# Second feed-forward input projection: gate and up tiles 5 to 17 computed with seven half-size products, with activations kept whole and split into high and low parts later

A Trainium2 kernel in Tile, reviewed for correctness before it was run.

## The reference

~~~python
import math
import jax, jax.numpy as jnp
from jax import lax
import numpy as np
D_MODEL = 1024
BATCH = 1
SEQ = 512
DEPTH = 1
CHUNK = 64
Q_BLOCK = 128
EPS = 1e-6
D_FF = 2816
N_MOD = 9
GDN_HEADS = 4
GDN_DK = 128
GDN_DV = 128
CONV_K = 4
MLA_HEADS = 4
MLA_NOPE = 128
MLA_ROPE = 64
MLA_V = 128
MLA_Q_LORA = 384
MLA_KV_LORA = 256
ROPE_BASE = 10000.0
GDN_WIDTH = GDN_HEADS * GDN_DV
MLA_WIDTH = MLA_HEADS * MLA_V
MIX_WIDTH = GDN_WIDTH + MLA_WIDTH
IN_SPLITS = (GDN_HEADS * GDN_DK,
             GDN_HEADS * GDN_DK,
             GDN_WIDTH,
             GDN_WIDTH,
             GDN_HEADS,
             GDN_HEADS,
             MLA_Q_LORA,
             MLA_KV_LORA,
             MLA_ROPE)
N_IN = sum(IN_SPLITS)
IN_OFFSETS = tuple(int(o) for o in np.cumsum(IN_SPLITS)[:-1])
kernel_name = "hybrid_gdn_mla_macaron_adaln_block"
def _rms(x, w=None):
    xf = x.astype(jnp.float32)
    y = xf * lax.rsqrt(jnp.mean(xf * xf, axis=-1, keepdims=True) + EPS)
    if w is not None:
        y = y * w.astype(jnp.float32)
    return y.astype(x.dtype)
def _l2n(x):
    return x * lax.rsqrt(jnp.sum(x * x, axis=-1, keepdims=True) + EPS)
def _modulate(x, shift, scale):
    return _rms(x) * (1.0 + scale[:, None, :]) + shift[:, None, :]
def _swiglu(h, w_in, w_out):
    gate, up = jnp.split(h @ w_in, 2, axis=-1)
    return (jax.nn.silu(gate) * up) @ w_out
def _rope(x, cos, sin):
    x1, x2 = jnp.split(x, 2, axis=-1)
    return jnp.concatenate([x1 * cos - x2 * sin, x2 * cos + x1 * sin], axis=-1)
def _causal_conv(x, w):
    return lax.conv_general_dilated(
        x, w[:, None, :].astype(x.dtype), window_strides=(1,),
        padding=[(CONV_K - 1, 0)], dimension_numbers=("NWC", "WIO", "NWC"),
        feature_group_count=x.shape[-1])
def _gated_delta_rule(q, k, v, g, beta):
    B, S, H, _ = q.shape
    nc = S // CHUNK
    def to_chunks(t):
        return t.reshape(B, nc, CHUNK, H, t.shape[-1]).transpose(0, 3, 1, 2, 4)
    q, k, v = to_chunks(q), to_chunks(k), to_chunks(v)
    g = g.reshape(B, nc, CHUNK, H).transpose(0, 3, 1, 2)
    beta = beta.reshape(B, nc, CHUNK, H).transpose(0, 3, 1, 2)
    G = jnp.cumsum(g, axis=-1)
    idx = jnp.arange(CHUNK)
    incl = idx[:, None] >= idx[None, :]
    strict = idx[:, None] > idx[None, :]
    decay = jnp.exp(jnp.where(incl, G[..., :, None] - G[..., None, :], -jnp.inf))
    kk = jnp.einsum('bhncd,bhnsd->bhncs', k, k)
    A = jnp.where(strict, beta[..., :, None] * kk * decay, 0.0)
    M = A + jnp.eye(CHUNK, dtype=A.dtype)
    rhs = jnp.concatenate([v * beta[..., None], k * (beta * jnp.exp(G))[..., None]], axis=-1)
    W = lax.linalg.triangular_solve(M, rhs, left_side=True, lower=True, unit_diagonal=True)
    u, wk = W[..., :GDN_DV], W[..., GDN_DV:]
    qk = jnp.einsum('bhncd,bhnsd->bhncs', q, k) * decay
    q_dec = q * jnp.exp(G)[..., None]
    k_dec = k * jnp.exp(G[..., -1:] - G)[..., None]
    g_last = jnp.exp(G[..., -1])
    xs = tuple(jnp.moveaxis(t, 2, 0) for t in (u, wk, q_dec, k_dec, qk, g_last))
    def step(state, inp):
        u_c, wk_c, qd_c, kd_c, qk_c, gl_c = inp
        v_new = u_c - jnp.einsum('bhck,bhkv->bhcv', wk_c, state)
        o_c = jnp.einsum('bhck,bhkv->bhcv', qd_c, state) + jnp.einsum('bhcs,bhsv->bhcv', qk_c, v_new)
        state = state * gl_c[..., None, None] + jnp.einsum('bhck,bhcv->bhkv', kd_c, v_new)
        return state, o_c
    s0 = jnp.zeros((B, H, GDN_DK, GDN_DV), jnp.float32)
    _, o = lax.scan(step, s0, xs)
    return o.transpose(1, 0, 3, 2, 4).reshape(B, S, H, GDN_DV)
def _hybrid_mixer(h, cos, sin, w_in, gdn_conv_w, gdn_a_log, gdn_dt_bias, gdn_norm_w,
                  mla_q_norm_w, mla_w_uq, mla_kv_norm_w, mla_w_ukv,
                  qkn_q_nope, qkn_q_rope, qkn_k_nope, qkn_k_rope, mla_out_norm_w, w_out):
    B, S, _ = h.shape
    nb = S // Q_BLOCK
    proj = h @ w_in
    gq, gk, gv, gz, ga, gb, cq, ckv, kr = jnp.split(proj, IN_OFFSETS, axis=-1)
    qkv = jax.nn.silu(_causal_conv(jnp.concatenate([gq, gk, gv], axis=-1), gdn_conv_w))
    q_a = qkv[..., :GDN_HEADS * GDN_DK].reshape(B, S, GDN_HEADS, GDN_DK).astype(jnp.float32)
    k_a = qkv[..., GDN_HEADS * GDN_DK:2 * GDN_HEADS * GDN_DK].reshape(B, S, GDN_HEADS, GDN_DK).astype(jnp.float32)
    v_a = qkv[..., 2 * GDN_HEADS * GDN_DK:].reshape(B, S, GDN_HEADS, GDN_DV).astype(jnp.float32)
    q_a = _l2n(q_a) * (GDN_DK ** -0.5)
    k_a = _l2n(k_a)
    beta = jax.nn.sigmoid(gb.astype(jnp.float32))
    g = -jnp.exp(gdn_a_log.astype(jnp.float32)) * jax.nn.softplus(
        ga.astype(jnp.float32) + gdn_dt_bias.astype(jnp.float32))
    o_a = _gated_delta_rule(q_a, k_a, v_a, g, beta).astype(h.dtype)
    o_a = _rms(o_a, gdn_norm_w) * jax.nn.silu(gz.reshape(B, S, GDN_HEADS, GDN_DV))
    qf = (_rms(cq, mla_q_norm_w) @ mla_w_uq).reshape(B, S, MLA_HEADS, MLA_NOPE + MLA_ROPE)
    kvf = (_rms(ckv, mla_kv_norm_w) @ mla_w_ukv).reshape(B, S, MLA_HEADS, MLA_NOPE + MLA_V)
    q_nope, q_rope = qf[..., :MLA_NOPE], qf[..., MLA_NOPE:]
    k_nope, v_b = kvf[..., :MLA_NOPE], kvf[..., MLA_NOPE:]
    scale = (MLA_NOPE + MLA_ROPE) ** -0.5
    q_nope = _rms(q_nope, qkn_q_nope) * scale
    q_rope = _rope(_rms(q_rope, qkn_q_rope), cos[:, :, None], sin[:, :, None]) * scale
    k_nope = _rms(k_nope, qkn_k_nope)
    k_rope = _rope(_rms(kr, qkn_k_rope), cos, sin)
    k_chunk = jnp.arange(S) // CHUNK
    q_chunk_b = k_chunk.reshape(nb, Q_BLOCK)
    qn_b = q_nope.reshape(B, nb, Q_BLOCK, MLA_HEADS, MLA_NOPE).transpose(1, 0, 2, 3, 4)
    qr_b = q_rope.reshape(B, nb, Q_BLOCK, MLA_HEADS, MLA_ROPE).transpose(1, 0, 2, 3, 4)
    def attend(blk):
        qn, qr, qc = blk
        s = (jnp.einsum('bqhd,bkhd->bhqk', qn, k_nope)
             + jnp.einsum('bqhd,bkd->bhqk', qr, k_rope)).astype(jnp.float32)
        s = jnp.where(qc[:, None] >= k_chunk[None, :], s, -jnp.inf)
        p = jax.nn.softmax(s, axis=-1).astype(v_b.dtype)
        return jnp.einsum('bhqk,bkhd->bqhd', p, v_b)
    o_b = lax.map(attend, (qn_b, qr_b, q_chunk_b))
    o_b = o_b.transpose(1, 0, 2, 3, 4).reshape(B, S, MLA_HEADS, MLA_V)
    o_b = _rms(o_b, mla_out_norm_w)
    mixed = jnp.concatenate([o_a.reshape(B, S, GDN_WIDTH), o_b.reshape(B, S, MLA_WIDTH)], axis=-1)
    return mixed @ w_out
def setup_inputs(seed: int = 0) -> dict:
    key = jax.random.key(seed)
    ks = jax.random.split(key, 32)
    f32 = jnp.float32
    L = DEPTH
    def nrm(k, shape, fan_in, mult=1.0):
        return jax.random.normal(k, shape, f32) * (mult * fan_in ** -0.5)
    def gain(k, shape):
        return 1.0 + 0.02 * jax.random.normal(k, shape, f32)
    x = jax.random.normal(ks[0], (BATCH, SEQ, D_MODEL), f32)
    c = jax.random.normal(ks[1], (BATCH, D_MODEL), f32)
    offset = jax.random.randint(ks[2], (BATCH, 1), 0, 4096, dtype=jnp.int32)
    positions = (offset + jnp.arange(SEQ, dtype=jnp.int32)[None, :]).astype(jnp.int32)
    dt = jnp.exp(jax.random.uniform(ks[10], (L, GDN_HEADS), f32, math.log(1e-3), math.log(1e-1)))
    return {
        "x": x,
        "c": c,
        "positions": positions,
        "w_ada": nrm(ks[3], (L, D_MODEL, N_MOD * D_MODEL), D_MODEL, 0.5),
        "b_ada": 0.02 * jax.random.normal(ks[4], (L, N_MOD * D_MODEL), f32),
        "ffn1_w_in": nrm(ks[5], (L, D_MODEL, 2 * D_FF), D_MODEL),
        "ffn1_w_out": nrm(ks[6], (L, D_FF, D_MODEL), D_FF),
        "w_in": nrm(ks[7], (L, D_MODEL, N_IN), D_MODEL),
        "gdn_conv_w": nrm(ks[8], (L, CONV_K, 3 * GDN_WIDTH), CONV_K),
        "gdn_a_log": jnp.log(jax.random.uniform(ks[9], (L, GDN_HEADS), f32, 1.0, 16.0)),
        "gdn_dt_bias": dt + jnp.log(-jnp.expm1(-dt)),
        "gdn_norm_w": gain(ks[11], (L, GDN_DV)),
        "mla_q_norm_w": gain(ks[12], (L, MLA_Q_LORA)),
        "mla_w_uq": nrm(ks[13], (L, MLA_Q_LORA, MLA_HEADS * (MLA_NOPE + MLA_ROPE)), MLA_Q_LORA),
        "mla_kv_norm_w": gain(ks[14], (L, MLA_KV_LORA)),
        "mla_w_ukv": nrm(ks[15], (L, MLA_KV_LORA, MLA_HEADS * (MLA_NOPE + MLA_V)), MLA_KV_LORA),
        "qkn_q_nope": gain(ks[16], (L, MLA_NOPE)),
        "qkn_q_rope": gain(ks[17], (L, MLA_ROPE)),
        "qkn_k_nope": gain(ks[18], (L, MLA_NOPE)),
        "qkn_k_rope": gain(ks[19], (L, MLA_ROPE)),
        "mla_out_norm_w": gain(ks[20], (L, MLA_V)),
        "w_out": nrm(ks[21], (L, MIX_WIDTH, D_MODEL), MIX_WIDTH),
        "ffn2_w_in": nrm(ks[22], (L, D_MODEL, 2 * D_FF), D_MODEL),
        "ffn2_w_out": nrm(ks[23], (L, D_FF, D_MODEL), D_FF),
    }
def reference(x, c, positions, w_ada, b_ada, ffn1_w_in, ffn1_w_out, w_in, gdn_conv_w,
              gdn_a_log, gdn_dt_bias, gdn_norm_w, mla_q_norm_w, mla_w_uq, mla_kv_norm_w,
              mla_w_ukv, qkn_q_nope, qkn_q_rope, qkn_k_nope, qkn_k_rope, mla_out_norm_w,
              w_out, ffn2_w_in, ffn2_w_out):
    half = MLA_ROPE // 2
    inv_freq = ROPE_BASE ** (-jnp.arange(half, dtype=jnp.float32) / half)
    ang = positions.astype(jnp.float32)[..., None] * inv_freq
    cos = jnp.cos(ang).astype(x.dtype)
    sin = jnp.sin(ang).astype(x.dtype)
    sc = jax.nn.silu(c)
    for l in range(DEPTH):
        mod = sc @ w_ada[l] + b_ada[l]
        sh1, s1, g1, sh2, s2, g2, sh3, s3, g3 = jnp.split(mod, N_MOD, axis=-1)
        h = _modulate(x, sh1, s1)
        x = x + 0.5 * g1[:, None, :] * _swiglu(h, ffn1_w_in[l], ffn1_w_out[l])
        h = _modulate(x, sh2, s2)
        y = _hybrid_mixer(h, cos, sin, w_in[l], gdn_conv_w[l], gdn_a_log[l], gdn_dt_bias[l],
                          gdn_norm_w[l], mla_q_norm_w[l], mla_w_uq[l], mla_kv_norm_w[l],
                          mla_w_ukv[l], qkn_q_nope[l], qkn_q_rope[l], qkn_k_nope[l],
                          qkn_k_rope[l], mla_out_norm_w[l], w_out[l])
        x = x + g2[:, None, :] * y
        h = _modulate(x, sh3, s3)
        x = x + 0.5 * g3[:, None, :] * _swiglu(h, ffn2_w_in[l], ffn2_w_out[l])
    return x
_drawn_inputs = setup_inputs
def setup_inputs(seed=0):
    import zlib
    import numpy as np
    out = dict(_drawn_inputs(seed))
    spreads = {}
    factors = {'gdn_a_log': 2.994,
     'gdn_norm_w': 8.0,
     'mla_q_norm_w': 8.0,
     'mla_kv_norm_w': 8.0,
     'qkn_q_nope': 8.0,
     'qkn_q_rope': 8.0,
     'qkn_k_nope': 8.0,
     'qkn_k_rope': 8.0,
     'mla_out_norm_w': 8.0}
    for name, (base, spread) in spreads.items():
        noise = np.random.default_rng([zlib.crc32(name.encode()), seed]).standard_normal(out[name].shape)
        drawn = base * np.exp(spread * noise) if base else spread * noise
        out[name] = __import__('jax').numpy.asarray(drawn.astype(out[name].dtype))
    for name, factor in factors.items():
        out[name] = (out[name] * factor).astype(out[name].dtype)
    return out
~~~

## The kernel before

This version passed the check below.

Parts that the change does not touch are left out, as marked.

~~~python
import math
from contextlib import contextmanager
import numpy as np
import concourse.bass as bass
import concourse.tile as tile
from concourse import mybir
from concourse.masks import make_identity
from concourse._compat import with_exitstack
F32 = mybir.dt.float32
F32R = mybir.dt.float32r
BF16 = mybir.dt.bfloat16
I32 = mybir.dt.int32
AF = mybir.ActivationFunctionType
ALU = mybir.AluOpType
AX = mybir.AxisListType
P = 128
NT = 512
D = 1024
KT = D // P
NB = NT // P
DFF = 2816
FT = DFF // P
EPS = 1e-6
HALF = NT // 2
KPARTS = ((0, 8), (8, 8), (16, 6))
def drain(*gens):
    gens = list(gens)
    while gens:
        for g in list(gens):
            if next(g, "end") == "end":
                gens.remove(g)
class Side:
    def __init__(self, wide=1):
        self.todo, self.open, self.wide, self.at = [], [], wide, 0
    def add(self, *gens):
        self.todo.extend(gens)
    def step(self, n=1):
        for _ in range(n):
            while len(self.open) < self.wide and self.todo:
                self.open.append(self.todo.pop(0))
            if not self.open:
                return
            self.at %= len(self.open)
            if next(self.open[self.at], "end") == "end":
                self.open.pop(self.at)
            else:
                self.at += 1
    def flush(self):
        while self.open or self.todo:
            self.step()
class Rates:
    def __init__(self, sides, rates):
        self.sides, self.rates, self.at = sides, rates, 0
    def step(self, n=1):
        self.at += n
        for side, r in zip(self.sides, self.rates):
            side.step(int(self.at * r + .01) - int((self.at - n) * r + .01))
class Halves:
    def __init__(self):
# ... lines 60 to 62 left out
class Block:
    def __init__(self, ctx, tc, ins, out):
        self.ctx, self.tc, self.nc, self.ins, self.out = ctx, tc, tc.nc, ins, out
        self.cp = ctx.enter_context(tc.tile_pool(name="cp", bufs=1))
        self.sp = ctx.enter_context(tc.tile_pool(name="sp", bufs=4))
        self.wp = ctx.enter_context(tc.tile_pool(name="wp", bufs=4))
        self.slots = ctx.enter_context(tc.tile_pool(name="slots", bufs=56))
        self.late = None
        self.psa = ctx.enter_context(tc.tile_pool(name="psa", bufs=3, space=bass.MemoryType.PSUM))
        self.psb = ctx.enter_context(tc.tile_pool(name="psb", bufs=5, space=bass.MemoryType.PSUM))
        self.n = 0
        self.mod = {}
        self.specs, self.raws, self.ready = [], [], []
        self.tabled = None
    def name(self, s):
        self.n += 1
        return f"{s}{self.n}"
    def slot(self, dt=F32, s="s", late=False):
        pool = self.slots if not (late and self.late) else self.late
        return pool.tile([P, NT], dt, tag="slot", name=self.name(s))
    def const(self, shape, dt=F32, s="c"):
        n = self.name(s)
        return self.cp.tile(shape, dt, tag=n, name=n)
    def small(self, w, s="m", bufs=4):
        return self.sp.tile([P, w], F32, tag=f"{s}{w}", name=self.name(s), bufs=bufs)
    def acc(self):
        return self.psa.tile([P, NT], F32, tag="a", name=self.name("pa"))
    def aux(self):
        return self.psb.tile([P, NT], F32, tag="b", name=self.name("pb"))
    def load(self, dst, src):
        return self.nc.sync.dma_start(dst, src)
    @contextmanager
    def traced(self):
        every = self.nc.cur_bb.bb.instructions
        last, found = every[-1], []
        yield found
        found += every[next(k for k in reversed(range(len(every))) if every[k] is last) + 1:]
    def follow(self, ins, name):
        self.tc.add_manual_dep(ins, name, mybir.DependencyInfo(
# ... lines 102 to 112 left out
    def matmuls_in_order(self, after=None):
# ... lines 114 to 116 left out
        for i in block:
            if i.engine == mybir.EngineType.PE and i.name not in self.loose:
                if after:
                    self.follow(i, after)
# ... lines 121 to 137 left out
    def rsqrt(self, v, n, y=None, t=None):
        nc = self.nc
        y = self.small(n, "ry", bufs=6) if y is None else y
        if n <= 8:
            nc.gpsimd.tensor_tensor(out=y, in0=v, in1=self.mhalf[:, :n], op=ALU.pow)
            return y
        t = self.small(n, "rt") if t is None else t
        nc.vector.tensor_scalar(out=t.bitcast(I32), in0=v.bitcast(I32), scalar1=1, scalar2=None,
                                op0=ALU.logical_shift_right)
        nc.vector.tensor_scalar(out=y.bitcast(I32), in0=t.bitcast(I32), scalar1=-1.0, scalar2=1597463007.0,
                                op0=ALU.mult, op1=ALU.add)
        for _ in range(3):
            nc.vector.tensor_tensor(out=t, in0=y, in1=y, op=ALU.mult)
            nc.vector.scalar_tensor_tensor(out=t, in0=t, scalar=-0.5, in1=v, op0=ALU.mult, op1=ALU.mult)
            nc.vector.scalar_tensor_tensor(out=y, in0=t, scalar=1.5, in1=y, op0=ALU.add, op1=ALU.mult)
        return y
    def split_w(self, raw, hi, lo):
        self.nc.scalar.copy(hi, raw)
        self.nc.vector.tensor_tensor(out=lo, in0=raw, in1=hi.bitcast(F32), op=ALU.subtract)
    def w_tiles(self):
        t = lambda dt, tag: self.wp.tile([P, 8, P], dt, tag=tag, name=self.name(tag))
        return t(F32, "wr"), t(F32R, "wh"), t(F32R, "wl")
    def halved(self, raw, kts=8):
        t = lambda tag: self.wp.tile([P, 8, P], F32R, tag=tag, name=self.name(tag))
        hi, lo = t("wh"), t("wl")
        self.split_w(raw[:, :kts, :], hi[:, :kts, :], lo[:, :kts, :])
        return hi, lo
    def raw_tile(self):
        return self.wp.tile([P, 8, P], F32, tag="wr", name=self.name("wr"))
    def unit(self, src, kts=8):
        raw = self.raw_tile()
        self.load(raw[:, :kts, :], src.rearrange("(k p) f -> p k f", p=P))
        return lambda: self.halved(raw, kts)
    def unit_wide(self, src):
        raw = self.raw_tile()
        self.load(raw.rearrange("p (k e) f -> p k (e f)", k=4), src.rearrange("(k p) f -> p k f", p=P))
        half = lambda w, e: w.rearrange("p (k e) f -> p k e f", k=4)[:, :, e, :]
        def both():
            hi, lo = self.halved(raw)
            return [(half(hi, e), half(lo, e)) for e in range(2)]
        return both
    def unit_slots(self, src):
        raws = [self.slot(s="fr") for _ in range(2)]
        for j, raw in enumerate(raws):
            self.load(raw.rearrange("p (k f) -> p k f", k=4), src[j * NT:(j + 1) * NT].rearrange("(k p) f -> p k f", p=P))
        def parts():
            hi, lo = Halves(), Halves()
            for raw in raws:
                h, l = self.split(raw, "f")
                hi.tiles.append(h)
                lo.tiles.append(l)
                if len(hi.tiles) == 2:
                    self.firsts.append((hi, lo))
                yield
        return parts()
    def unit_krab(self):
        w = self.ins["w_in"][0]
        raw = self.raw_tile()
        self.nc.gpsimd.memset(raw[:, :, 72:], 0.0)
        self.load(raw[:, :, 0:64], w[:, 2696:2760].rearrange("(k p) f -> p k f", p=P))
        self.load(raw[:, :, 64:72], w[:, 2048:2056].rearrange("(k p) f -> p k f", p=P))
        return lambda: self.halved(raw)
    def plan_units(self):
        ins = self.ins
        cols = lambda w, c: self.specs.append(lambda: self.unit(w[:, c:c + P]))
        def ffn(w1, w2, first, ts):
            for f in range(first, FT):
                cols(w1, f * P)
                cols(w1, DFF + f * P)
            for t in ts:
                for k0, n in KPARTS:
                    self.specs.append(lambda k0=k0, n=n, t=t: self.unit(w2[k0 * P:(k0 + n) * P, t * P:(t + 1) * P], n))
        ffn(ins["ffn1_w_in"][0], ins["ffn1_w_out"][0], 3, range(KT))
        w = ins["w_in"][0]
        for c in (2056, 2184, 2312, 2440, 2568):
            cols(w, c)
        self.specs.append(self.unit_krab)
        for c0 in (512, 0, 1024, 1536):
            for h in range(4):
                cols(w, c0 + h * P)
        for r in (4, 0):
            for t in range(0, KT, 2):
                self.specs.append(lambda r=r, t=t: self.unit_wide(ins["w_out"][0][r * P:(r + 4) * P, t * P:(t + 2) * P]))
        ffn(ins["ffn2_w_in"][0], ins["ffn2_w_out"][0], 0, range(KT))
        first = len(self.specs) - 2 * FT - len(KPARTS) * KT
        del self.specs[first:first + 3]
    def preload(self, n):
        while len(self.raws) < n and self.specs:
            self.raws.append(self.specs.pop(0)())
    def prefetch(self, n):
        while len(self.ready) < n and (self.raws or self.specs):
            self.preload(1)
            self.ready.append(self.raws.pop(0)())
    def next_unit(self, ahead=1):
        self.prefetch(1 + ahead)
        return self.ready.pop(0)
    def mm3(self, out, wh, wl, xh, xl, start, stop):
        mm = self.nc.tensor.matmul
        mm(out, wh, xh, start=start, stop=False)
        mm(out, wh, xl, start=False, stop=False)
        mm(out, wl, xh, start=False, stop=stop)
    def dense(self, p, unit, xs, ts=slice(0, NT), k0=0, k1=KT, last=KT - 1, off=0):
        hi, lo = unit
        for k in range(k0, k1):
            xh, xl = xs[k + off]
            self.mm3(p[:, ts], hi[:, k, :], lo[:, k, :], xh[:, ts], xl[:, ts], k + off == 0, k + off == last)
    def setup(self):
        nc, ins = self.nc, self.ins
        self.vecs = self.slot(s="vecs")[:, :P]
        self.load(self.vecs[72:80, :], ins["c"].rearrange("o (t p) -> (o t) p", p=P))
        self.load(self.vecs[0:72, :], ins["b_ada"].rearrange("o (t p) -> (o t) p", p=P))
        xd = ins["x"][0]
        self.xtok = [[self.slot(s="xt") for _ in range(2)] for _ in range(NB)]
        for b in range(NB):
            for j in range(2):
                self.load(self.xtok[b][j], xd[b * P:(b + 1) * P, j * NT:(j + 1) * NT])
        self.ident = self.const([P, P], s="ident")
        make_identity(nc, self.ident)
# ... lines 256 to 258 left out
        nc.gpsimd.memset(self.mhalf, -0.5)
        nc.scalar.activation(self.small(1, "warm"), self.ones[:, 0:1], AF.Silu)
    def phase0(self):
        nc = self.nc
        xall = self.const([P, KT, NT], s="xT")
        self.xT = [xall[:, t, :] for t in range(KT)]
        ss = self.const([P, 2 * NB], s="ss")
        loads = [self.phase0_load(0), self.phase0_load(1)]
        pv = self.aux()
        nc.tensor.transpose(pv[:, :80], self.vecs[:80, :], self.ident[:80, :80])
        self.sc = self.const([P, 8], s="sc")
        nc.scalar.activation(self.sc, pv[:, 72:80], AF.Silu)
        self.vT = self.const([P, 72], s="vT")
        nc.vector.tensor_copy(self.vT, pv[:, :72])
        self.sel4 = self.const([P, 1], s="sel4")
        nc.vector.tensor_reduce(out=self.sel4, in_=self.ident[:, 0:P:32], axis=AX.X, op=ALU.add)
        def raw(b, j):
            pt = self.aux()
            for t in range(4):
# ... lines 278 to 282 left out
        for i in (2, 0, 1, 3):
            raw(*tiles[i])
        v = self.small(NB, "v")
        nc.vector.tensor_reduce(out=v, in_=ss.rearrange("p (b j) -> p b j", j=2), axis=AX.X, op=ALU.add)
        r = self.rms_cols(v, NB, D)
        for i in (4, 5, 6):
            raw(*tiles[i])
        self.c1, self.c2 = self.const([P, KT], s="sh"), self.const([P, KT], s="s1")
        self.new_h()
        def columns(kt, sg, pg):
            k = slice(kt, kt + 1)
            for m in range(2):
                nc.tensor.matmul(pg[:, 256 + m:257 + m], sg[:, m * P:m * P + P], self.sel4, start=True, stop=True)
            nc.vector.tensor_tensor(out=self.c1[:, k], in0=pg[:, 256:257], in1=self.vT[:, k], op=ALU.add)
            nc.vector.scalar_tensor_tensor(out=self.c2[:, k], in0=pg[:, 257:258], scalar=1.0, in1=self.vT[:, 8 + kt:9 + kt],
                                           op0=ALU.add, op1=ALU.add)
        def weights(kt):
            raw, hi, lo = loads[kt][1]
            self.split_w(raw[:, :6, :], hi[:, :6, :], lo[:, :6, :])
            return hi, lo
        xn = self.slot(s="xn")
        for b in range(NB):
# ... lines 305 to 307 left out
        cols = self.phase0_cols(0, loads[0][0])
        raw0, wh, wl = (x[:, :6, :] for x in loads[0][1])
        w = wh, wl
        nc.scalar.copy(wh, raw0)
        pt = self.aux()
        for b in range(NB):
# ... lines 314 to 319 left out
        nc.vector.tensor_scalar(out=m, in0=t, scalar1=self.c2[:, 0:1], scalar2=self.c1[:, 0:1], op0=ALU.mult, op1=ALU.add)
        nc.vector.tensor_tensor(out=hl, in0=m, in1=hh.bitcast(F32), op=ALU.subtract)
        nc.vector.tensor_tensor(out=wl, in0=raw0, in1=wh.bitcast(F32), op=ALU.subtract)
        raw(*tiles[7])
        pu = [self.acc() for _ in range(3)] + [self.aux() for _ in range(3)]
        for kt in range(KT):
            (hi, lo), (xh, xl) = w, self.h[kt]
            more = kt + 1 < KT
            if kt + 2 < KT:
                loads.append(self.phase0_load(kt + 2))
            if kt == 0:
                for j in range(6):
                    nc.tensor.matmul(pu[j], hi[:, j, :], xh, start=True, stop=False)
                rb = self.slot(s="rb")
                nc.scalar.copy(rb, self.spread_diag(dg, NB))
            for j in range(6):
                if j == 0 and more:
                    cols = self.phase0_cols(kt + 1, loads[kt + 1][0])
                    if kt > 0:
                        w = weights(kt + 1)
                if j == 2 and more:
                    columns(kt + 1, *cols)
                    self.modulate([kt + 1], slice(0, NT), rb, self.c2, self.c1)
                    if kt == 0:
                        w = weights(kt + 1)
# ... lines 345 to 350 left out
    def phase0_load(self, kt):
        a1, win = self.ins["w_ada"][0], self.ins["ffn1_w_in"][0]
        a = self.p0.tile([P, KT, 2, P], F32, tag="ar", name=self.name("ar"))
# ... lines 354 to 408 left out
    def square_in(self, t, ts, acc):
# ... lines 410 to 415 left out
        nc.scalar.activation(sq[:, :w], self.xT[t][:, ts], AF.Square)
        eng = nc.gpsimd if w < NT and ts.start == 0 else nc.vector
        eng.tensor_tensor(out=acc[:, ts], in0=acc[:, ts], in1=sq[:, :w], op=ALU.add)
    def square_add(self, t, ts, acc, sq):
        w = ts.stop - ts.start
        new = acc[:, ts] if t == 0 else self.slot(s="sq")[:, :w]
        self.nc.scalar.activation(new, self.xT[t][:, ts], AF.Square)
        if sq is not None:
            self.nc.vector.tensor_tensor(out=acc[:, ts], in0=acc[:, ts], in1=sq, op=ALU.add)
        return new if t else None
    def square_half(self, t, ts):
        sq = self.slot(s="sq")[:, :HALF]
        self.nc.scalar.activation(sq, self.xT[t][:, ts], AF.Square)
        return sq
    def add_sums(self, pc, sq, first=False, last=False):
        for b in range(HALF // P):
            self.nc.tensor.matmul(pc[:, b:b + 1], sq[:, b * P:(b + 1) * P], self.ones[:, 0:1], start=first and b == 0,
                                  stop=last, skip_group_check=True)
    def norm_half(self, half, pc, j):
        ts = slice(half * HALF, half * HALF + HALF)
        n = HALF // P
        r = self.rms_cols(pc[:, :n], n, D)
        yield
# ... lines 439 to 441 left out
        yield
        yield from self.modulated(range(KT), ts, rb, self.mod[j + 1], self.mod[j])
    def first_units(self, units, lag, norms):
        na, nb, sums = norms
        n = len(units)
        ps = [self.acc() for _ in range(n)]
        begin = 2 if max(lag) else 1
        for half in range(2):
            ts = slice(half * HALF, half * HALF + HALF)
            for g in range(KT + (0 if half else max(lag))):
                next(nb if half else na, None)
                for i in range(n):
                    kt = g if half else g - lag[i]
                    if 0 <= kt < KT:
                        self.dense(ps[i], units[i], self.h, ts, kt, kt + 1)
                if half == 0:
                    if g == begin:
                        sums()
                    if g in (begin, begin + 1) or g > begin + 2:
                        next(nb, None)
                elif g == 3 or g == 5 and not max(lag):
                    self.prefetch(g // 2)
        drain(na, nb)
        return ps
    def colsum(self, sq):
        nc = self.nc
# ... lines 468 to 477 left out
    def ada_rest(self, groups, late=False):
# ... lines 479 to 481 left out
        def pair(kc, o):
            src = a1[kc * P:(kc + 2) * P, o:o + NT]
            if late:
                a = [self.slot(s="ar") for _ in range(2)]
                for e in range(2):
                    self.load(a[e], src[e * P:(e + 1) * P])
                return a
            a = self.early.tile([P, 2, NT], F32, tag="ar", name=self.name("ar"), bufs=3)
            self.load(a, src.rearrange("(k p) n -> p k n", p=P))
            return [a[:, e] for e in range(2)]
        for g in groups:
            accs = []
            for c in range(4 * g, min(4 * g + 4, 14)):
                acc = self.slot(s="aa") if late else self.early.tile([P, NT], F32, tag="aa", name=self.name("aa"), bufs=6)
                for kc in range(0, KT, 2):
                    for e, a in enumerate(pair(kc, 2 * D + c * NT)):
                        sc = self.sc[:, kc + e:kc + e + 1]
                        if kc + e == 0:
                            nc.vector.tensor_scalar(out=acc, in0=a, scalar1=sc, scalar2=None, op0=ALU.mult)
                        else:
                            nc.vector.scalar_tensor_tensor(out=acc, in0=a, scalar=sc, in1=acc, op0=ALU.mult, op1=ALU.add)
                    yield
                    if waiting and kc in (2, 4):
                        if next(waiting, "end") == "end":
                            waiting = None
                accs.append(acc)
            waiting = self.ada_columns(g, accs)
        yield
        yield
        for _ in waiting:
            yield
            yield
    def ada_columns(self, g, accs):
        nc = self.nc
        pr = self.aux()
        n = len(accs)
        for q, a in enumerate(accs):
            nc.tensor.matmul(pr[32 * q:32 * q + 32, :], self.ones[:, :32], a, start=True, stop=True,
                             tile_position=(0, 32 * q))
        rw = self.slot(s="rw")
        nc.vector.tensor_copy(rw[:32 * n, :], pr[:32 * n, :])
        yield
        pt = self.aux()
        for s in range(4):
            nc.tensor.transpose(pt[:, s * P:s * P + 32 * n], rw[:32 * n, s * P:(s + 1) * P], self.ident[:32 * n, :32 * n])
        col = self.const([P, 4 * n], s="mod")
        src = pt.rearrange("p (s q) -> p s q", s=4)[:, :, 0:32 * n:32]
        bias = self.vT[:, 16 + 16 * g:16 + 16 * g + 4 * n].rearrange("p (q s) -> p s q", s=4)
        nc.vector.tensor_tensor(out=col.rearrange("p (q s) -> p s q", s=4), in0=src, in1=bias, op=ALU.add)
        for h in range(n // 2):
            j = 2 + 2 * g + h
            part = col[:, 8 * h:8 * h + 8]
            if j in (4, 7):
                nc.vector.tensor_scalar(out=part, in0=part, scalar1=1.0, scalar2=None, op0=ALU.add)
            if j in (2, 8):
                nc.vector.tensor_scalar(out=part, in0=part, scalar1=0.5, scalar2=None, op0=ALU.mult)
            self.mod[j] = part
    def glu(self, pg, pu, late=False):
        nc = self.nc
        s = self.slot(s="sg")
        nc.scalar.activation(s, pg, AF.Silu)
        a = self.slot(s="af")
        nc.vector.tensor_tensor(out=a, in0=s, in1=pu, op=ALU.mult)
        ah, al = self.slot(F32R, "ah", late), self.slot(F32R, "al", late)
        nc.scalar.copy(ah, a)
        nc.vector.tensor_tensor(out=al, in0=a, in1=ah.bitcast(F32), op=ALU.subtract)
        return ah, al
    def proj(self, p=None):
        u = self.next_unit()
        p = p or self.acc()
        self.dense(p, u, self.h)
        return p
    def late_enter(self, n):
        self.late_pool = self.tc.tile_pool(name="late", bufs=n)
        self.late = self.late_pool.__enter__()
    def late_exit(self):
        self.late_pool.__exit__(None, None, None)
        self.late = None
    def ffn1(self):
        with self.tc.tile_pool(name="p0", bufs=3) as self.p0:
            with self.in_order():
                pu = self.phase0()
        self.late_pool = self.tc.tile_pool(name="early", bufs=4)
        self.early = self.late_pool.__enter__()
        with self.behind():
            act = [self.glu(pu[f], pu[3 + f]) for f in range(3)]
        side, consts = Side(), Side()
        side.add(self.ada_rest((0, 1)))
        consts.add(self.mixer_consts())
        def units(f0, f1):
            for f in range(f0, f1):
                ps = []
                for _ in range(2):
                    u, p = self.next_unit(), self.acc()
                    for k in (0, 4):
                        self.dense(p, u, self.h, k0=k, k1=k + 4)
                    side.step()
                    ps.append(p)
                side.step(1)
                consts.step()
                act.append(self.glu(*ps, f >= 17))
        with self.behind():
            units(3, 6)
        units(6, 17)
        side.flush()
        self.late_exit()
        self.late_enter(12)
        units(17, FT)
        return act
    def down(self, act, gate, norm=None):
        nc = self.nc
        accum = self.slot(s="na") if norm else None
        full, ha, hb = slice(0, NT), slice(0, HALF), slice(HALF, NT)
        def update(t, ts, p):
            nc.vector.scalar_tensor_tensor(out=self.xT[t][:, ts], in0=p[:, ts], scalar=gate[:, t:t + 1],
                                           in1=self.xT[t][:, ts], op0=ALU.mult, op1=ALU.add)
        def finish(t, ts, p):
            update(t, ts, p)
            if norm:
                self.square_in(t, ts, accum)
        def parts(t, ts, units=None, by=8):
            p = self.acc()
            for i, (k0, n) in enumerate(KPARTS):
                u = units[i] if units else self.next_unit()
                for k in range(0, n, by):
                    self.dense(p, u, act, ts, k, min(k + by, n), FT - 1, k0)
                    yield
            if norm and ts != full:
                update(t, ts, p)
            else:
                finish(t, ts, p)
        last = KT - 1
        side = Side()
        if norm:
            side.add(self.ada_rest((2, 3), True))
        for t in range(last):
            if norm and t == 1:
                self.masks()
            for i, _ in enumerate(parts(t, full)):
                side.step((2, 1, 2)[i])
                if not norm and i == 1 and t > 0:
                    self.store(t - 1, range(NB))
        side.flush()
        units = [self.next_unit(ahead=0) for _ in KPARTS]
        if not norm:
            for i, _ in enumerate(parts(last, ha, units)):
                if i == 1:
                    self.store(last - 1, range(NB))
            for i, _ in enumerate(parts(last, hb, units)):
                if i == 1:
                    self.store(last, range(2))
            self.store(last, range(2, 4))
            return None
        with self.in_order():
            self.preload(3)
            for i, _ in enumerate(parts(last, ha, units)):
                if i == 1:
                    self.prefetch(1)
            sa = self.square_half(last, ha)
            self.new_h()
            pa, pb = self.aux(), self.aux()
            na, nb = self.norm_half(0, pa, norm), self.norm_half(1, pb, norm)
            for i, _ in enumerate(parts(last, hb, units, 2)):
                if i == 0:
                    self.add_sums(pa, accum[:, ha], first=True)
                    self.add_sums(pb, accum[:, hb], first=True)
                if i == 2:
                    self.add_sums(pa, sa, last=True)
                if i == 2 or i > 3:
                    next(na)
                if i == 4:
                    self.prefetch(2)
            self.prefetch(3)
            sb = self.square_half(last, hb)
        return na, nb, lambda: self.add_sums(pb, sb, last=True)
    def store(self, t, blocks):
        nc = self.nc
        b0, n = blocks[0], len(blocks)
        p = self.aux()
        for i, b in enumerate(blocks):
            nc.tensor.transpose(p[:, i * P:(i + 1) * P], self.xT[t][:, b * P:(b + 1) * P], self.ident)
        o = self.slot(s="o")
        nc.scalar.copy(o[:, :n * P], p[:, :n * P])
        self.load(self.out[0][b0 * P:(b0 + n) * P, t * P:(t + 1) * P].rearrange("(b p) n -> p b n", p=P),
                  o[:, :n * P].rearrange("p (b n) -> p b n", b=n))
    def ffn2(self, norms):
        act = []
        with self.in_order(self.ends):
            ps = self.first_units(self.firsts, (0, 0, 0), norms)
        with self.behind():
            act.append(self.glu(ps[0], ps[1]))
            act.append(self.glu(ps[2], self.proj(self.aux())))
        for f in range(2, FT):
            pg = self.proj()
            act.append(self.glu(pg, self.proj(), f >= 17))
        self.down(act, self.mod[8])
    def bc(self, col, n, w=P):
        return col.unsqueeze(2).to_broadcast([col.shape[0], n, w])
    def mixer_consts(self):
        nc, ins = self.nc, self.ins
        cw = self.slot(s="cw")[:57, :P]
        pos_i = self.slot(I32, s="posi")[:NB, :P]
        vb = self.const([P, 136], s="vb")
        with self.tc.issue_after(self.loaded.ins):
            self.load(cw[:48, :], ins["gdn_conv_w"][0].rearrange("j (t p) -> (j t) p", p=P))
            self.load(pos_i, ins["positions"].rearrange("o (b p) -> (o b) p", p=P))
            row = 48
            self.vcol = {}
            for name, n in (("mla_q_norm_w", 3), ("mla_kv_norm_w", 2), ("gdn_norm_w", 1), ("qkn_q_nope", 1),
                            ("qkn_k_nope", 1), ("mla_out_norm_w", 1)):
                self.load(cw[row:row + n, :], ins[name].rearrange("o (t p) -> (o t) p", p=P))
                self.vcol[name] = row
                row += n
            o = 0
            for name, n in (("gdn_a_log", 4), ("gdn_dt_bias", 4), ("qkn_q_rope", 64), ("qkn_k_rope", 64)):
                self.load(vb[:, o:o + n], ins[name][0].partition_broadcast(P))
                o += n
        self.alog, self.dtb, self.gqr, self.gkr = vb[:, 0:4], vb[:, 4:8], vb[:, 8:72], vb[:, 72:136]
        yield
        p = self.aux()
        nc.tensor.transpose(p[:, :57], cw, self.ident[:57, :57])
        self.cwT = self.const([P, 57], s="cwT")
        nc.vector.tensor_copy(self.cwT, p[:, :57])
        pos_f = self.slot(s="posf")[:NB, :P]
        nc.vector.tensor_copy(pos_f, pos_i)
        yield
        p = self.aux()
        nc.tensor.transpose(p[:, :NB], pos_f, self.ident[:NB, :NB])
# ... lines 710 to 723 left out
        for nm, gain, sc in (("q", self.gqr, 192.0 ** -0.5), ("k", self.gkr, 1.0)):
            both = self.slot(s="rope").rearrange("p (e b c) -> p e b c", e=2, b=NB)
            c, s = both[:, 0], both[:, 1]
            for j in range(2):
                gj = gain[:, 32 * j:32 * j + 32].unsqueeze(1).to_broadcast([P, NB, 32])
                go = gain[:, 32 - 32 * j:64 - 32 * j].unsqueeze(1).to_broadcast([P, NB, 32])
                nc.vector.scalar_tensor_tensor(out=c[:, :, 32 * j:32 * j + 32], in0=cv, scalar=sc, in1=gj, op0=ALU.mult,
                                               op1=ALU.mult)
                nc.vector.scalar_tensor_tensor(out=s[:, :, 32 * j:32 * j + 32], in0=sv, scalar=sc if j else -sc, in1=go,
                                               op0=ALU.mult, op1=ALU.mult)
            self.rope_c[nm], self.rope_s[nm] = c, s
# ... lines 735 to 737 left out
    def masks(self):
        nc = self.nc
        tile = self.slot(s="mk")
        room = iter([tile[:, i * P:(i + 1) * P] for i in range(4)])
        g = nc.gpsimd
        half = next(room).bitcast(BF16)
        self.eye, self.emask = half[:, :P], half[:, P:]
        nc.vector.tensor_copy(self.eye, self.ident)
        g.memset(self.emask, 0.0)
        g.affine_select(out=self.emask, in_=self.emask, pattern=[[1, P]], compare_op=ALU.is_ge, fill=-1.0e30, base=0,
                        channel_multiplier=-1)
        self.triu = next(room)
        g.affine_select(out=self.triu, in_=self.ones, pattern=[[1, P]], compare_op=ALU.is_ge, fill=0.0, base=0,
                        channel_multiplier=-1)
        self.dmask = next(room)
        dv = self.dmask.rearrange("p (j i) -> p j i", i=16)
        g.affine_select(out=dv, in_=self.ones.rearrange("p (j i) -> p j i", i=16), pattern=[[-16, 8], [0, 16]],
                        compare_op=ALU.is_ge, fill=0.0, base=0, channel_multiplier=1)
        g.affine_select(out=dv, in_=dv, pattern=[[16, 8], [0, 16]], compare_op=ALU.is_ge, fill=0.0, base=15,
                        channel_multiplier=-1)
        self.lmask = next(room)
        mv = self.lmask.rearrange("p (j i) -> p j i", i=16)
        g.affine_select(out=mv, in_=self.ones.rearrange("p (j i) -> p j i", i=16), pattern=[[-16, 8], [0, 16]],
# ... lines 761 to 774 left out
    def sincos(self, ang):
# ... lines 776 to 786 left out
        for _ in range(2):
# ... lines 788 to 791 left out
            kh = kr.bitcast(F32)
            v.tensor_tensor(out=kl, in0=k, in1=kh, op=ALU.subtract)
            yield
            for src, c in ((kh, 0), (kl, 0), (kh, 1), (kl, 1), (kh, 2), (kl, 2), (kh, 3)):
# ... lines 796 to 818 left out
        return cos, sin
    def split(self, src, nm):
        nc = self.nc
        hi, lo = self.slot(F32R, nm + "h"), self.slot(F32R, nm + "l")
        nc.scalar.copy(hi, src)
        nc.vector.tensor_tensor(out=lo, in0=src, in1=hi.bitcast(F32), op=ALU.subtract)
        return hi, lo
    def mul(self, out, a, b, eng=None):
        (eng or self.nc.vector).tensor_tensor(out=out, in0=a, in1=b, op=ALU.mult)
    def dense_units(self, n, side, steps, finish):
        for i in range(n):
            u, p = self.next_unit(), self.acc()
# ... lines 831 to 834 left out
    def latents(self, norms):
# ... lines 836 to 842 left out
        with self.behind():
            return self.latents_rest(ps, wq, wkv)
    def latents_rest(self, ps, wq, wkv):
        nc = self.nc
        def gather(ps):
            parts, acc = [], None
            for p in ps:
# ... lines 850 to 883 left out
    def up_weight(self, name, gain, kts, width):
# ... lines 885 to 903 left out
        yield out
    def up_mm(self, parts, ws, width, b):
        p = self.acc()
        ts = slice(b * P, (b + 1) * P)
# ... lines 908 to 910 left out
        return p
    def up(self, lat, ws, width):
        parts, r = lat
        out = [[None, None] for _ in range(NB)]
# ... lines 915 to 1075 left out
    def base_blocks(self):
        nc, v = self.nc, self.nc.vector
        a_d = self.dp.tile([16, 4, 32, 32], F32, tag="a_d", name="a_d")
        t_d = self.dp.tile([16, 8, 16, 16], F32, tag="t_d", name="t_d")
# ... lines 1080 to 1378 left out
    def rope(self, out, x, c, s):
# ... lines 1380 to 1388 left out
        nc.vector.tensor_tensor(out=out, in0=v1, in1=v2, op=ALU.add)
    def attend(self, i, h, v, late):
        nc = self.nc
        for _ in range(late):
# ... lines 1393 to 1445 left out
    def mixer(self, norms):
        nc, tc = self.nc, self.tc
        lat = self.latents(norms)
        self.dp = self.ctx.enter_context(tc.tile_pool(name="dp", bufs=1, space=bass.MemoryType.DRAM))
# ... lines 1450 to 1532 left out
        early.flush()
        def loosely(side, n):
            with self.traced() as block:
                side.step(n)
            self.loose.update(i.name for i in block)
        self.mixed[:4] = [(self.slot(F32R, "mh"), self.slot(F32R, "ml")) for _ in range(4)]
        with self.matmuls_in_order():
            gated, self.gated = Side(), 0
            for p in range(NB):
# ... lines 1542 to 1551 left out
                if p == 1:
                    def half():
                        while self.gated < 2:
                            yield
# ... lines 1556 to 1627 left out
_INS = ['x', 'c', 'positions', 'w_ada', 'b_ada', 'ffn1_w_in', 'ffn1_w_out', 'w_in', 'gdn_conv_w', 'gdn_a_log',
        'gdn_dt_bias', 'gdn_norm_w', 'mla_q_norm_w', 'mla_w_uq', 'mla_kv_norm_w', 'mla_w_ukv', 'qkn_q_nope',
        'qkn_q_rope', 'qkn_k_nope', 'qkn_k_rope', 'mla_out_norm_w', 'w_out', 'ffn2_w_in', 'ffn2_w_out']
def kernel(**inputs):
# ... lines 1632 to 1636 left out
    for name in _INS:
        a = _np.ascontiguousarray(inputs[name])
        arrays[f"in_{name}"] = a
        ins[name] = nc.dram_tensor(f"in_{name}", a.shape, mybir.dt.from_np(a.dtype), kind="ExternalInput").ap()
    out = nc.dram_tensor("out_x", (1, NT, D), F32, kind="ExternalOutput").ap()
# ... lines 1642 to 1646 left out
~~~

## The change

For thirteen of the twenty-two tiles of `ffn2`, the gate and up projections are treated as one 2x2 block product (gate/up by K halves by token halves) and computed with seven block products instead of eight, in the Winograd form. Weight combinations are built by a generator that runs beside the previous tile's matmuls, and activation combinations are built once by `combined`. To make room for the combined operands, activations stay as one fp32 tile until the seven-product tiles are finished. They are then split into F32R pairs, spread over the main slot pool and a reopened `late` pool.

~~~diff
--- before.py
+++ after.py
@@ -22,8 +22,9 @@
 FT = DFF // P
 EPS = 1e-6
 HALF = NT // 2
 KPARTS = ((0, 8), (8, 8), (16, 6))
+SEVEN = range(5, 18)
 def drain(*gens):
     gens = list(gens)
     while gens:
         for g in list(gens):
@@ -167,8 +168,117 @@
     def unit(self, src, kts=8):
         raw = self.raw_tile()
         self.load(raw[:, :kts, :], src.rearrange("(k p) f -> p k f", p=P))
         return lambda: self.halved(raw, kts)
+    def unit_pair(self, w, c):
+        raws = [self.raw_tile() for _ in range(2)]
+        for raw, o in zip(raws, (c, DFF + c)):
+            self.load(raw, w[:, o:o + P].rearrange("(k p) f -> p k f", p=P))
+        return lambda: self.sevenths(*raws)
+    def sevenths(self, g, u):
+        nc = self.nc
+        lo4, hi4 = slice(0, 4), slice(4, 8)
+        a11, a12, a21, a22 = g[:, lo4], g[:, hi4], u[:, lo4], u[:, hi4]
+        new = lambda dt, tag: self.seven.tile([P, 8, P], dt, tag=tag, name=self.name(tag))
+        sub = lambda out, x, y: nc.vector.tensor_tensor(out=out, in0=x, in1=y, op=ALU.subtract)
+        def parts(raw, n=8):
+            hi, lo = (self.wp.tile([P, 8, P], F32R, tag=t, name=self.name(t)) for t in ("wh", "wl"))
+            nc.scalar.copy(hi[:, :n], raw[:, :n])
+            yield hi, lo
+            sub(lo[:, :n], raw[:, :n], hi[:, :n].bitcast(F32))
+            yield
+        def steps():
+            out = {}
+            gate = parts(g)
+            hi, lo = next(gate)
+            out[1], out[2] = (hi[:, lo4], lo[:, lo4]), (hi[:, hi4], lo[:, hi4])
+            s12, s34 = new(F32, "sf"), new(F32, "sf")
+            nc.vector.tensor_tensor(out=s12[:, lo4], in0=a21, in1=a22, op=ALU.add)
+            sub(s12[:, hi4], s12[:, lo4], a11)
+            yield
+            next(gate)
+            p12 = parts(s12)
+            hi, lo = next(p12)
+            out[5], out[6] = (hi[:, lo4], lo[:, lo4]), (hi[:, hi4], lo[:, hi4])
+            yield
+            sub(s34[:, lo4], a11, a21)
+            sub(s34[:, hi4], a12, s12[:, hi4])
+            yield
+            next(p12)
+            p34 = parts(s34)
+            hi, lo = next(p34)
+            out[7], out[3] = (hi[:, lo4], lo[:, lo4]), (hi[:, hi4], lo[:, hi4])
+            yield
+            next(p34)
+            yield
+            hi, lo = (self.seven.tile([P, 4, P], F32R, tag=t, name=self.name(t)) for t in ("sh", "sl"))
+            nc.scalar.copy(hi, a22)
+            sub(lo, a22, hi.bitcast(F32))
+            out[4] = hi, lo
+            yield
+            self.weights7 = out
+        return steps()
+    def combined(self):
+        nc, v = self.nc, self.nc.vector
+        f = lambda x: x.bitcast(F32)
+        l, r = slice(0, HALF), slice(HALF, NT)
+        sub = lambda out, x, y: v.tensor_tensor(out=out, in0=x, in1=y, op=ALU.subtract)
+        self.t7 = {1: [], 2: [], 3: [], 4: []}
+        for j in range(4):
+            x = []
+            for h in (self.h[j], self.h[j + 4]):
+                x.append(self.slot(s="hx"))
+                v.tensor_tensor(out=x[-1], in0=f(h[0]), in1=f(h[1]), op=ALU.add)
+            yield
+            a, b = x
+            t12, t34 = self.slot(s="t7"), self.slot(s="t7")
+            sub(t12[:, l], a[:, r], a[:, l])
+            sub(t12[:, r], b[:, r], t12[:, l])
+            yield
+            sub(t34[:, l], b[:, r], a[:, r])
+            sub(t34[:, r], b[:, l], t12[:, r])
+            yield
+            for t, n in ((t12, 1), (t34, 3)):
+                hi, lo = self.split(t, "t")
+                self.t7[n].append((hi[:, l], lo[:, l]))
+                self.t7[n + 1].append((hi[:, r], lo[:, r]))
+            yield
+    def seven_products(self, w, side):
+        nc = self.nc
+        l, r = slice(0, HALF), slice(HALF, NT)
+        half = lambda ks, ts: [(self.h[k][0][:, ts], self.h[k][1][:, ts]) for k in ks]
+        xs = {1: half(range(4), l), 2: half(range(4, 8), l), 3: half(range(4, 8), r), 4: self.t7[4], 5: self.t7[1],
+              6: self.t7[2], 7: self.t7[3]}
+        za, zb, zc = self.acc()[:, :HALF], self.aux()[:, :HALF], self.aux()[:, :HALF]
+        sa, sb, sg, up = (self.slot(s=n) for n in ("pa", "pb", "sg", "up"))
+        def product(z, n, start):
+            hi, lo = w[n]
+            for j in range(4):
+                xh, xl = xs[n][j]
+                for i, (a, b) in enumerate(((hi, xh), (hi, xl), (lo, xh))):
+                    nc.tensor.matmul(z, a[:, j, :], b, start=start and j == 0 and i == 0, stop=j == 3 and i == 2,
+                                     skip_group_check=not start)
+            side.step()
+        add = lambda out, x, y: nc.vector.tensor_tensor(out=out, in0=x, in1=y, op=ALU.add)
+        product(za, 1, True)
+        nc.scalar.copy(sa[:, l], za)
+        product(zc, 2, True)
+        add(sg[:, l], zc, sa[:, l])
+        nc.scalar.activation(sg[:, l], sg[:, l], AF.Silu)
+        product(za, 6, False)
+        nc.scalar.copy(sa[:, r], za)
+        product(zb, 7, True)
+        nc.scalar.copy(sb[:, l], zb)
+        product(za, 5, False)
+        nc.scalar.copy(sb[:, r], za)
+        product(zb, 4, False)
+        add(up[:, r], sb[:, l], sb[:, r])
+        add(up[:, l], zb, sa[:, r])
+        product(za, 3, False)
+        nc.scalar.activation(sg[:, r], za, AF.Silu)
+        a = self.slot(s="af")
+        self.mul(a, sg, up)
+        return a
     def unit_wide(self, src):
         raw = self.raw_tile()
         self.load(raw.rearrange("p (k e) f -> p k (e f)", k=4), src.rearrange("(k p) f -> p k f", p=P))
         half = lambda w, e: w.rearrange("p (k e) f -> p k e f", k=4)[:, :, e, :]
@@ -199,10 +309,13 @@
         return lambda: self.halved(raw)
     def plan_units(self):
         ins = self.ins
         cols = lambda w, c: self.specs.append(lambda: self.unit(w[:, c:c + P]))
-        def ffn(w1, w2, first, ts):
+        def ffn(w1, w2, first, ts, seven=()):
             for f in range(first, FT):
+                if f in seven:
+                    self.specs.append(lambda f=f: self.unit_pair(w1, f * P))
+                    continue
                 cols(w1, f * P)
                 cols(w1, DFF + f * P)
             for t in ts:
                 for k0, n in KPARTS:
@@ -217,10 +330,10 @@
                 cols(w, c0 + h * P)
         for r in (4, 0):
             for t in range(0, KT, 2):
                 self.specs.append(lambda r=r, t=t: self.unit_wide(ins["w_out"][0][r * P:(r + 4) * P, t * P:(t + 2) * P]))
-        ffn(ins["ffn2_w_in"][0], ins["ffn2_w_out"][0], 0, range(KT))
-        first = len(self.specs) - 2 * FT - len(KPARTS) * KT
+        first = len(self.specs)
+        ffn(ins["ffn2_w_in"][0], ins["ffn2_w_out"][0], 0, range(KT), SEVEN)
         del self.specs[first:first + 3]
     def preload(self, n):
         while len(self.raws) < n and self.specs:
             self.raws.append(self.specs.pop(0)())
@@ -535,14 +648,17 @@
                 nc.vector.tensor_scalar(out=part, in0=part, scalar1=1.0, scalar2=None, op0=ALU.add)
             if j in (2, 8):
                 nc.vector.tensor_scalar(out=part, in0=part, scalar1=0.5, scalar2=None, op0=ALU.mult)
             self.mod[j] = part
-    def glu(self, pg, pu, late=False):
+    def glu(self, pg, pu, late=False, whole=False):
         nc = self.nc
         s = self.slot(s="sg")
         nc.scalar.activation(s, pg, AF.Silu)
         a = self.slot(s="af")
         nc.vector.tensor_tensor(out=a, in0=s, in1=pu, op=ALU.mult)
+        return a if whole else self.glu_parts(a, late)
+    def glu_parts(self, a, late=False):
+        nc = self.nc
         ah, al = self.slot(F32R, "ah", late), self.slot(F32R, "al", late)
         nc.scalar.copy(ah, a)
         nc.vector.tensor_tensor(out=al, in0=a, in1=ah.bitcast(F32), op=ALU.subtract)
         return ah, al
@@ -668,13 +784,51 @@
         act = []
         with self.in_order(self.ends):
             ps = self.first_units(self.firsts, (0, 0, 0), norms)
         with self.behind():
-            act.append(self.glu(ps[0], ps[1]))
-            act.append(self.glu(ps[2], self.proj(self.aux())))
-        for f in range(2, FT):
-            pg = self.proj()
-            act.append(self.glu(pg, self.proj(), f >= 17))
+            act.append(self.glu(ps[0], ps[1], whole=True))
+            act.append(self.glu(ps[2], self.proj(self.aux()), whole=True))
+        self.late_exit()
+        self.late_pool = self.tc.tile_pool(name="seven", bufs=2)
+        self.seven = self.late_pool.__enter__()
+        side = Side()
+        side.add(self.combined())
+        for f in range(2, SEVEN[0]):
+            p = []
+            for _ in range(2):
+                u, q = self.next_unit(), self.acc()
+                for k in (0, 4):
+                    self.dense(q, u, self.h, k0=k, k1=k + 4)
+                    side.step()
+                p.append(q)
+            act.append(self.glu(*p, whole=True))
+        side.flush()
+        drain(self.next_unit(ahead=0))
+        for f in SEVEN:
+            w = self.weights7
+            if f + 1 in SEVEN:
+                side.add(self.next_unit(ahead=0))
+            else:
+                self.prefetch(1)
+            act.append(self.seven_products(w, side))
+            side.flush()
+        self.late_exit()
+        self.late_enter(12)
+        def parted():
+            for i in range(SEVEN[-1] + 1):
+                act[i] = self.glu_parts(act[i], i > 12)
+                yield
+        side.add(parted())
+        for f in range(SEVEN[-1] + 1, FT):
+            p = []
+            for _ in range(2):
+                u, q = self.next_unit(), self.acc()
+                for k in (0, 4):
+                    self.dense(q, u, self.h, k0=k, k1=k + 4)
+                    side.step(2)
+                p.append(q)
+            act.append(self.glu(*p, f < FT - 2))
+        side.flush()
         self.down(act, self.mod[8])
     def bc(self, col, n, w=P):
         return col.unsqueeze(2).to_broadcast([col.shape[0], n, w])
     def mixer_consts(self):
~~~

## The check

The check is the build for the chip, then a run in the instruction-level simulator with its race detector on. The run must end, and the outputs must be finite and agree with the reference within bounds. The ways it can end:

A. it passes
B. a data race: two accesses to the same memory (SBUF, PSUM or DRAM) that nothing orders, a PSUM bank conflict among them
C. a semaphore race: a wait that different increments can meet, or an increment or clear that is not ordered with a wait and can change what the wait sees
D. deadlock or hang: instructions wait on each other for ever, whether the build finds the cycle, the simulator stops, or the run times out
E. NaN or inf turns up in an output or on the way
F. wrong values: finite, but they differ from the reference by more than the check allows
G. a read of memory that was never written or still holds another tile's data, or an access out of bounds
H. the build refuses the kernel: no space, an operand or instruction that the hardware rules do not allow, or a check of the builder such as low-precision accumulation
I. the chip stops the program with an error

## The review, before the run

**Algebra.** `s12` holds S1=a21+a22 and S2=S1-a11; `s34` holds S3=a11-a21 and S4=a12-S2. `combined` gives T1=b12-b11, T2=b22-T1, T3=b22-b12 and b21-T2. `za` runs P1, +P6, +P5, +P3 and ends as gate-right. `zc`+`sa[:, l]` is gate-left. `zb`+`sa[:, r]` is P7+P4+U2, which is up-left. `sb[:, l]`+`sb[:, r]` is P7+U4, which is up-right. The fourth T operand has its sign flipped, so P4 is added, which is consistent. The values are right.

**PSUM.** Each tile uses one `acc` (of 3) and two `aux` (of 5), each in its own bank. Products 1, 2 and 7 start their banks. Products 6, 5, 3 and 4 accumulate with `start=False` on columns already written, and no other start touches those banks. Copies between products read a closed group, and Tile orders them. Each `add` takes at most one PSUM input, as the Trainium skill's PSUM page requires.

**Unit order.** `first = len(self.specs)` before the second `ffn` still deletes gate 0, up 0 and gate 1. Prefetching pair 5 early loads its two raw tiles and creates a generator; `drain(self.next_unit(ahead=0))` runs it. `steps` has six yields and a seventh resumption sets `weights7`. Seven `side.step()` calls plus `flush` cover that.

**Weight tiles.** One pair takes three `wh` and three `wl` out of 4. The next pair's first tile takes the spare. Its second waits for products 1 and 2, its third for product 5. Products never wait on the next pair, so there is no cycle. `sf` has two tiles per pair, consumed inside preparation. `sh`/`sl` with two buffers cover the current and next tiles.

**Main slots during the seven-product loop.** There are 16 for `h`, 16 for `t7`, 17 whole activations, 4 working tiles and the new `af`: 54 of 56. Overlap between tiles only makes the next one wait.

**SBUF.** The `seven` pool needs 8+4+4=16 KiB per partition. A 12-slot `late` needs 24 KiB. If the `late` pool open on entry has its usual size, the space fits. Part of the mixer is not shown, which leaves a small doubt.

**Late pool: least trust.** After the loop, `self.late_enter(12)` gives 12 slots under the one tag "slot". Two places draw on it:

- `act[i] = self.glu_parts(act[i], i > 12)` over `range(SEVEN[-1] + 1)`, that is 0..17. Indices 13, 14, 15, 16 and 17 are late, with two tiles each (`ah`, `al`): 10.
- `act.append(self.glu(*p, f < FT - 2))` for f=18..21. FT is 22, so 18 and 19 are late: 4.

That is 14 tiles in 12 slots. In order of first write: f=18 splits 0..7, then its own pair (2). f=19 splits 8..15, of which 13..15 take 6 (8), then its own pair (10). f=20 splits 16 (12), and then `act[17]` finds nothing free.

No late tile is released early. `down` reads every entry through `self.dense(p, u, act, ts, k, min(k + by, n), FT - 1, k0)` for every output tile, and the last reads are in `parts(last, hb, units)`. The first output tile already needs `act[17]` at part (16, 6), k=1. So the slot for `act[17]` waits for the end of `down`, and `down` waits for `act[17]`. `slot` has no fallback to the main pool once `self.late` is set.

The old code put five pairs (10 tiles) there. The main pool would have had room: at this point it holds 16 `h`, 26 split parts, 4 for f=20 and 21, and a few temporaries.

**Numerics.** Combinations are formed in fp32 and split again, so extra rounding is small.

Chances: A 4%, B 1%, C 1%, D 87%, E 1%, F 2%, G 1%, H 3%, I 0%.
Forecast: D.

## The result

The version deadlocked.

~~~text
DeadlockException: Deadlock detected!
Tile ah1760_8907 (needed by I-8909, InstTensorCopy from kernel.py::662) is waiting for a slot of tag 'slot' of pool 'late' (bufs=12); all of that tag's slots are held by ah1724_8778, ah1744_8852, ah1746_8868, ah1748_8872, ah1752_8880, ah1758_8903, al1725_8779, al1745_8853, al1747_8869, al1749_8873, al1753_8881, al1759_8904.
Tile wh1818_9309 (needed by I-9311, InstTensorCopy from kernel.py::156) is waiting for a slot of tag 'wh' of pool 'wp' (bufs=4); all of that tag's slots are held by wh1787_9065, wh1797_9151, wh1809_9245, wh1814_9283.
Tile pa1816_9306 (needed by I-9313, InstMatmult from kernel.py::349) is waiting for a slot of tag 'a' of pool 'psa' (bufs=3); all of that tag's slots are held by pa1782_9032, pa1792_9118, pa1804_9212.
Tile wr1832_9431 (needed by I-9432, InstDMACopy from kernel.py::94) is waiting for a slot of tag 'wr' of pool 'wp' (bufs=4); all of that tag's slots are held by wr1817_9307, wr1820_9337, wr1825_9375, wr1829_9401.
If the tiles on a line above must be live at the same time, raise bufs= for their tag or give some of them another tag.
  line 1796, in kernel: with tile.TileContext(nc) as tc:
~~~

## The repair

A later version passed the same check. Against the failing version:

~~~diff
--- before.py
+++ after.py
@@ -820,19 +820,19 @@
         side.add(parted())
         for f in range(SEVEN[-1] + 1, FT):
             p = []
             for _ in range(2):
                 u, q = self.next_unit(), self.acc()
                 for k in (0, 4):
                     self.dense(q, u, self.h, k0=k, k1=k + 4)
                     side.step(2)
                 p.append(q)
-            act.append(self.glu(*p, f < FT - 2))
+            act.append(self.glu(*p, f == SEVEN[-1] + 1))
         side.flush()
         self.down(act, self.mod[8])
     def bc(self, col, n, w=P):
         return col.unsqueeze(2).to_broadcast([col.shape[0], n, w])
     def mixer_consts(self):
         nc, ins = self.nc, self.ins
         cw = self.slot(s="cw")[:57, :P]
         pos_i = self.slot(I32, s="posi")[:NB, :P]
         vb = self.const([P, 136], s="vb")
~~~

## Why

**The fault.** The `late` pool reopened by `self.late_enter(12)` has twelve slots under the one tag "slot". Two statements draw on it with independent conditions:

- `act[i] = self.glu_parts(act[i], i > 12)`, for `i` from 0 to 17, makes 13 to 17 late: five pairs, ten tiles.
- `act.append(self.glu(*p, f < FT - 2))`, for `f` from 18 to 21 with `FT` 22, makes 18 and 19 late: two pairs, four tiles.

That is fourteen long-lived tiles for twelve slots. `slot` has no fallback while `self.late` is set.

**Order of first writes.** Each trip of the last loop takes eight side steps, one split each until all eighteen are done. Trip `f=18` splits 0 to 7 in the main pool and then writes its own late pair. Trip `f=19` splits 8 to 15, of which 13, 14 and 15 are late, and writes its own late pair. Trip `f=20` splits 16, which fills slots eleven and twelve, and then 17.

The names in the message agree. Between `al1725` and `ah1744` lie eighteen names: two units of `wr`, `wh`, `wl` and one accumulator each (8), and the splits of 8 to 12 (10). So `ah1724` belongs to `act[18]`, and `ah1744`, `ah1746` and `ah1748` to 13, 14 and 15. By the same count `ah1752` is 19, `ah1758` is 16, and the waiter `ah1760` is 17.

**Code order and the cycle.** All twelve holders are written before the waiter. Their readers, in `down`, come after it. A late tile is free only when all eight output tiles have read it.

The waiter needs one of those slots. Output tile 0 needs `act[17]` in part (16, 6), so its accumulator `pa1782` cannot close. Counting names through `down`, `pa1792` and `pa1804` are tiles 1 and 2, which stop at the same operand. With three `psa` slots, tile 3 gets no accumulator (`pa1816`). Tiles 3 to 7 therefore never read the late tiles, and no slot comes free.

The other lines of the message follow from this. `wh1787`, `wh1797` and `wh1809` are the third weight parts of tiles 0, 1 and 2, and `wh1814` is the first part of tile 3. With `wh` full, the raw weight tiles behind them cannot be split, so `wr1832` waits as well.

**The repair.** The only line changed is the last condition, now `f == SEVEN[-1] + 1`, true for `f=18` alone. Late demand becomes 10 + 2 = 12, exactly the pool. The pair of `f=19` moves to the main pool, which then holds at most about 50 of its 56 slots in trip `f=21`: 16 for `h`, 26 for 0 to 12, 6 for 19 to 21, and two temporaries. This is a cure, because the excess demand is gone. The later version passed the same check.

The seven-product arithmetic, `unit_pair`, `sevenths` and `combined` have nothing to do with the fault; the repair leaves them as they were.

**Not settled.** `late_enter(14)` would also match the demand of fourteen. Whether the extra 4 KiB per partition fits is not run.

## On a chip

No program for the chip came out of this version: slot allocation failed while Tile scheduled the kernel, so nothing could do harm there. If the same waits had been emitted they could never be met, and the Trainium skill's "Debugging Trainium Hangs" lists an unsatisfiable set of waits as a cause of hangs. That second step is inference from the code and the message, not run.

## The review in hindsight

The forecast was right, and so was the place. The deciding step was to add both users of the reopened pool, ten tiles and four, against `late_enter(12)`, and then to walk the first writes: "f=20 splits 16 (12), and then `act[17]` finds nothing free". The tool named that very tile as the waiter and the six pairs the walk had listed as holders.

One link was thin. The review went from "The first output tile already needs `act[17]`" straight to the cycle, as if later output tiles could not run ahead. They could: the message shows tiles 1 and 2 with accumulators allocated and already down to their third weight part. What stops the rest is `self.psa`, with `bufs=3`: three unfinished accumulators leave none for tile 3. Naming that pool would have closed the argument.

## What to carry to other kernels

When a change moves long-lived tiles into a small pool from more than one place, list every index that meets each condition and add the tiles up against `bufs`. Then walk the first writes in code order and ask whether any holder's last reader can run without the tile that waits. Include the accumulator and weight pools in that walk, because they decide how far later work can run ahead. After such an edit, check that the conditions together cover the pool's size exactly or less.
